# A change to a kernel

A Trainium2 kernel in Tile for eight cores. Each change is traced through the code before it is run; then its result is given, and at the end why.

## The inputs

From the reference program:

~~~python
D_MODEL = 1024
BATCH = 1
SEQ = 256
DEPTH = 2
D_MIX = D_MODEL
GMLP_HEADS = 8
FNET_GROUPS = 8
GMLP_WIDTH = D_MIX // 2
FNET_WIDTH = D_MIX - GMLP_WIDTH
GMLP_HEAD_DIM = GMLP_WIDTH // GMLP_HEADS
FNET_GROUP_DIM = FNET_WIDTH // FNET_GROUPS
CHUNK = 128
IN_COLS = 2 * GMLP_WIDTH + FNET_WIDTH
PEER_HEADS = 8
PEER_KEYS = 128
PEER_EXPERTS = PEER_KEYS * PEER_KEYS
PEER_TOPK = 16
PEER_QDIM = 256
PEER_HALF = PEER_QDIM // 2
PEER_BLOCK = 128
N_MOD = 6
EPS = 1e-6
kernel_name = 'hybrid_gmlp_fnet_peer_adaln'
_drawn_inputs = setup_float32
def setup_float32(seed: int = 0) -> dict:
    key = jax.random.key(0)
    ks = jax.random.split(key, 22)
    def nrm(k, shape, scale):
        return jax.random.normal(k, shape, jnp.float32) * scale
    L, D = DEPTH, D_MODEL
    return {
        'x': nrm(ks[0], (BATCH, SEQ, D), 1.0),
        'c': nrm(ks[1], (BATCH, D), 1.0),
        'mod_w': nrm(ks[2], (L, D, N_MOD * D), D ** -0.5),
        'mod_b': nrm(ks[3], (L, N_MOD * D), 0.02),
        'norm1_g': 1.0 + nrm(ks[4], (L, D), 0.02),
        'w_in': nrm(ks[5], (L, D, IN_COLS), D ** -0.5),
        'gmlp_ws': nrm(ks[6], (L, GMLP_HEADS, CHUNK, CHUNK), CHUNK ** -0.5),
        'gmlp_bs': 1.0 + nrm(ks[7], (L, GMLP_HEADS, CHUNK), 0.02),
        'fnet_w': nrm(ks[8], (L, FNET_GROUPS, FNET_GROUP_DIM, FNET_GROUP_DIM), FNET_GROUP_DIM ** -0.5),
        'fnet_b': nrm(ks[9], (L, FNET_GROUPS, FNET_GROUP_DIM), 0.02),
        'gain_a': 1.0 + nrm(ks[10], (L, GMLP_WIDTH), 0.02),
        'gain_b': 1.0 + nrm(ks[11], (L, FNET_WIDTH), 0.02),
        'w_out': nrm(ks[12], (L, D_MIX, D), D_MIX ** -0.5),
        'norm2_g': 1.0 + nrm(ks[13], (L, D), 0.02),
        'peer_wq': nrm(ks[14], (L, D, PEER_HEADS * PEER_QDIM), D ** -0.5),
        'peer_k1': nrm(ks[15], (L, PEER_HEADS, PEER_KEYS, PEER_HALF), PEER_HALF ** -0.5),
        'peer_k2': nrm(ks[16], (L, PEER_HEADS, PEER_KEYS, PEER_HALF), PEER_HALF ** -0.5),
        'peer_u': nrm(ks[17], (L, PEER_EXPERTS, D), D ** -0.5),
        'peer_v': nrm(ks[18], (L, PEER_EXPERTS, D), PEER_HEADS ** -0.5),
        'final_g': 1.0 + nrm(ks[19], (D,), 0.02),
    }
def setup_float32(seed=0):
    import zlib
    import numpy as np
    out = dict(_drawn_inputs(seed))
    spreads = {}
    factors = {'gmlp_bs': 12.944,
     'gain_a': 10.27,
     'gain_b': 9.858,
     'final_g': 22.987,
     'fnet_b': 2.849,
     'norm2_g': 13.752}
    for name, (base, spread) in spreads.items():
        noise = np.random.default_rng([zlib.crc32(name.encode()), seed]).standard_normal(out[name].shape)
        drawn = base * np.exp(spread * noise) if base else spread * noise
        out[name] = __import__('jax').numpy.asarray(drawn.astype(out[name].dtype))
    for name, factor in factors.items():
        out[name] = (out[name] * factor).astype(out[name].dtype)
    return out
def setup_inputs():
    return {k: jnp.asarray(v).astype(jnp.bfloat16) for k, v in setup_float32(0).items()}
~~~

## The kernel

This version passes the check below. Parts that the changes do not touch are left out, as marked.

~~~python
import math
import numpy as np
from concourse import mybir
import concourse.bass as bass
AF = mybir.ActivationFunctionType
OP = mybir.AluOpType
AX = mybir.AxisListType
BF = mybir.dt.bfloat16
F16 = mybir.dt.float16
F32 = mybir.dt.float32
U16 = mybir.dt.uint16
I32 = mybir.dt.int32
G8 = [list(range(8))]
EPS = 1e-6
def input_shard_spec():
    A = ("core_a", "core_b", "hbm")
    return {
        "gmlp_ws": (None, A, None, None),
        "gmlp_bs": (None, A, None),
        "fnet_w": (None, A, None, None),
        "fnet_b": (None, A, None),
        "peer_wq": (None, None, A),
# ... lines 23 to 27 left out
def _constants():
# ... lines 29 to 33 left out
    a2 = 2 * np.pi * np.outer(d, d) / 64.0
# ... lines 35 to 37 left out
    iota = np.tile(127 - np.arange(128)[None], (128, 1))
# ... lines 39 to 42 left out
BLOCKS = ((0, 2, 16), (2, 8, 5), (8, 16, 1))
NCAND = sum((a1 - a0) * nb for a0, a1, nb in BLOCKS)
def _tags():
    keys = np.tile(127 - np.arange(128), 2)
    pairs = np.concatenate([(255 - (16 * np.arange(a0, a1)[:, None] + np.arange(nb)[None])).ravel()
                            for a0, a1, nb in BLOCKS])
    return np.tile(np.concatenate([keys, pairs])[None], (128, 1)).astype(np.int32)
def kernel(tc, ins, outs):
    nc = tc.nc
    V, S, P, T, SY = nc.vector, nc.scalar, nc.gpsimd, nc.tensor, nc.sync
    E = mybir.EngineType
    cdram = nc.inline_tensor(_constants(), name="kconst")
    tdram = nc.inline_tensor(_tags(), name="ktags")
    SYNC = mybir.DependencyInfo(mybir.DependencyClass.Sync, mybir.DependencyReason.DATA)
    import contextlib
    with contextlib.ExitStack() as es:
        cp = es.enter_context(tc.sbuf_pool(name="cp", bufs=1))
        wk = es.enter_context(tc.sbuf_pool(name="wk", bufs=1))
        stg = es.enter_context(tc.sbuf_pool(name="stg", bufs=8))
        uvp = es.enter_context(tc.sbuf_pool(name="uvp", bufs=16))
# ... lines 63 to 66 left out
        def ps(shape, dt=F32, tag="m"):
            pool = {"t": pt, "m": pm, "o": po}[tag]
            return pool.tile(shape, dt, name="ps_" + tag, tag=tag)
        def coll(dst, src, pat, kind):
            with tc.collective(replica_groups=G8, shared_outs=[dst], sems=1) as cc:
                (r,) = cc.sems
                inc = cc.remote_dma_broadcast_einops(dst, src, remote_sem=r, **{kind: pat})
                cc.wait_inc(r, inc, acquire=[dst])
        def warm(n):
            pw = ps([128, 512], F32, "o")
            for _ in range(n):
                T.matmul(pw[:], dmw[:, 0:128], dmw[:], start=True, stop=True)
        paced = []
        def bulk(dst, src, depth=3, after=None):
            d = SY.dma_start(dst, src)
            if after is not None:
                tc.add_manual_dep(d.ins, after.ins.name, SYNC, reason="leave the queues to an exchange")
            if len(paced) >= depth:
                tc.add_manual_dep(d.ins, paced[-depth].ins.name, SYNC, reason="pace weight loads")
            paced.append(d)
        crow = cp.tile([8, 128], BF, name="crow")
        S.dma_start(crow[:], ins["c"][0].rearrange("(c p) -> c p", p=128))
        pida = S.partition_id()
        kc = cp.tile([128, 1536], F16, name="kc")
        SY.dma_start(kc[:, 0:512], cdram[:, 0:512])
        xin = wk.tile([128, 2, 1024], BF, name="xin", tag="at")
        for j in range(2):
            SY.dma_start(xin[:, j, :], ins["x"][0, 128 * j:128 * j + 128, :])
        pid = SY.partition_id()
        dmw = cp.tile([128, 512], BF, name="dmw")
        V.memset(dmw[:], 1.0)
        dmy = cp.tile([128, 4], F32, name="dmy")
        V.memset(dmy[:], 1.0)
        def table(func):
            S.activation(dmy[:, 0:1], dmy[:, 1:2], func)
        mw = [ins["mod_w"][l].rearrange("(c p) n -> p c n", p=128) for l in range(2)]
        wma = wk.tile([128, 8, 256], BF, name="wma", tag="gr", bufs=2)
        S.dma_start(wma[:], mw[0][:, :, bass.ds(pida * 256, 256)])
        table(AF.Gelu)
        id16, iota16, mask16 = kc[:, 0:128], kc[:, 128:256], kc[:, 256:384]
        rev16 = kc[:, 240:256]
        cd16 = kc[0:64, 384:512]
        csn = kc[:, 512:1536].rearrange("p (q c s) -> p q c s", q=2, c=2)
        rowa = cp.tile([28, 128], BF, name="rowa")
        rowb = cp.tile([42, 128], BF, name="rowb")
        P.memset(rowb[:], 0.0)
        P.dma_start(rowa[0:16, :], ins["norm1_g"][:].rearrange("l (c p) -> (l c) p", p=128))
        P.dma_start(rowb[0:16, :], ins["norm2_g"][:].rearrange("l (c p) -> (l c) p", p=128))
        P.dma_start(rowb[16:32, 0:64], ins["gain_a"][:].rearrange("l (c p) -> (l c) p", p=64))
        P.dma_start(rowb[16:32, 64:128], ins["gain_b"][:].rearrange("l (c p) -> (l c) p", p=64))
        P.dma_start(rowb[32:40, :], ins["final_g"][:].rearrange("(c p) -> c p", p=128))
        P.dma_start(rowb[40:42, 64:128], ins["fnet_b"][:].rearrange("l o p -> (l o) p"))
        tags = cp.tile([128, 256 + NCAND], I32, name="tags")
        SY.dma_start(rowa[16:18, :], ins["mod_b"][0, bass.ds(pid * 256, 256)].rearrange("(m p) -> m p", p=128))
        SY.dma_start(rowa[18:22, :], ins["mod_b"][0, bass.ds(pid * 512 + 2048, 512)].rearrange("(m p) -> m p", p=128))
        SY.dma_start(rowa[22:28, :], ins["mod_b"][1, bass.ds(pid * 768, 768)].rearrange("(m p) -> m p", p=128))
        win, wsr, k1r, k2r, fwr, bsr, wq, wout = {}, {}, {}, {}, {}, {}, {}, {}
        def load_small(l):
            win[l] = wk.tile([128, 8, 192], BF, name="win", tag="win")
            for q in (2, 1, 0):
                SY.dma_start(win[l][:, :, q * 64:(q + 1) * 64],
                             ins["w_in"][l].rearrange("(c p) n -> p c n", p=128)[:, :, bass.ds(pid * 64 + q * 512, 64)])
                if q == 2:
                    fwr[l] = cp.tile([64, 64], BF, name=f"fwr{l}")
                    SY.dma_start(fwr[l][:], ins["fnet_w"][l, 0])
            k1r[l] = cp.tile([128, 128], BF, name=f"k1r{l}")
            k2r[l] = cp.tile([128, 128], BF, name=f"k2r{l}")
            wsr[l] = cp.tile([128, 128], BF, name=f"wsr{l}")
            SY.dma_start(wsr[l][:], ins["gmlp_ws"][l, 0])
            bsr[l] = cp.tile([1, 128], BF, name=f"bsr{l}")
            SY.dma_start(bsr[l][:], ins["gmlp_bs"][l])
        def load_k(l):
            SY.dma_start(k1r[l][:], ins["peer_k1"][l, 0])
            SY.dma_start(k2r[l][:], ins["peer_k2"][l, 0])
        def load_q(l):
            wq[l] = wk.tile([128, 8, 256], BF, name="wq", tag="wq")
            for h in range(2):
                bulk(wq[l][:, 4 * h:4 * h + 4, :],
                     ins["peer_wq"][l, 512 * h:512 * h + 512, :].rearrange("(c p) n -> p c n", p=128))
        def load_wout(l):
            wout[l] = wk.tile([128, 8, 1024], BF, name="wout", tag="wout")
            for c in range(0, 1024, 256):
                for h in range(2):
                    bulk(wout[l][64 * h:64 * h + 64, :, c:c + 256],
                         ins["w_out"][l, 512 * h:512 * h + 512, c:c + 256].rearrange("(r p) d -> p r d", p=64), 3 + (l == 0))
        rawu, vv = {}, {}
        def load_u(l, e0=0, e1=16, after=None):
            for e in range(e0, e1):
                raw = stg.tile([128, 1024], BF, name="stg", tag="stg")
                bulk(raw[:], ins["peer_u"][l, e * 128:(e + 1) * 128, :], 3, after if e == e0 else None)
                rawu.setdefault(l, []).append(raw)
        def load_v(l, e0=0, e1=16):
            for e in range(e0, e1):
                t = uvp.tile([128, 1024], BF, name="vv", tag="vv")
                bulk(t[:], ins["peer_v"][l, e * 128:(e + 1) * 128, :])
                vv.setdefault(l, []).append(t)
        wmb, wm1 = [], []
        def load_mod0(after):
            for h in range(2):
                t = wk.tile([128, 4, 512], BF, name="wmb", tag=("w", "gs")[h], bufs=2)
                for q in range(2):
                    bulk(t[:, 2 * q:2 * q + 2], mw[0][:, 4 * h + 2 * q:4 * h + 2 * q + 2, bass.ds(pid * 512 + 2048, 512)],
                         4, None if h or q else after)
                wmb.append(t)
        def load_mod1():
            for k in range(8):
                t = stg.tile([128, 1024], BF, name="stg", tag="stg")
                bulk(t[:, 0:768], mw[1][:, k, bass.ds(pid * 768, 768)])
                wm1.append(t)
        load_small(0)
        SY.dma_start(kc[:, 512:1536], cdram[:, 512:1536])
        xown = cp.tile([32, 1024], BF, name="xown")
        for j in range(2):
            SY.dma_start(xown[16 * j:16 * j + 16, :], ins["x"][0, bass.ds(pid * 16 + 128 * j, 16), :])
        eps = cp.tile([128, 1], F32, name="eps")
        V.memset(eps[:], EPS)
        onb = cp.tile([128, 128], BF, name="onb")
        V.memset(onb[:], 1.0)
        mhalf = cp.tile([128, 2], F32, name="mhalf")
        V.memset(mhalf[:], -0.5)
        idb = cp.tile([128, 128], BF, name="idb")
        V.tensor_copy(idb[:], id16)
        mkb = cp.tile([128, 128], BF, name="mkb")
        V.tensor_copy(mkb[:], mask16)
        iox = cp.tile([128, 128, 8], BF, name="iox")
        P.tensor_copy(iox[:], iota16.unsqueeze(2).to_broadcast([128, 128, 8]))
        warm(6)
        prc = ps([128, 8], BF, "t")
        T.transpose(prc[:], crow[:], idb[0:8, 0:8])
        ccol = cp.tile([128, 8], F32, name="ccol")
        V.tensor_copy(ccol[:], prc[:])
        th = cp.tile([128, 8], F32, name="th")
        S.activation(th[:], ccol[:], AF.Tanh, scale=0.5)
        V.tensor_scalar(th[:], th[:], 0.5, 0.5, OP.mult, OP.add)
        V.tensor_tensor(th[:], th[:], ccol[:], OP.mult)
        sc2 = cp.tile([128, 8, 2], BF, name="sc2")
        V.tensor_copy(sc2[:, :, 0], th[:])
        V.tensor_tensor(sc2[:, :, 1], th[:], sc2[:, :, 0], OP.subtract)
        modlast = []
        def do_mod(name, n, lhs, bias):
            pmod = ps([128, n, 2], F32, "t")
            for m in range(n):
                for k in range(8):
                    T.matmul(pmod[:, m, :], lhs(k, m), sc2[:, k, :], start=(k == 0), stop=(k == 7))
            mo = cp.tile([128, n], F32, name="mo" + name)
            V.tensor_tensor(mo[:], pmod[:, :, 0], bias, OP.add)
            last = V.tensor_tensor(mo[:], mo[:], pmod[:, :, 1], OP.add)
            ma = cp.tile([128, 8, n], F32, name="ma" + name)
            modlast.append(last)
            coll(ma[:], mo[:], "R p f -> S p R f", "repeat")
            return ma[:].rearrange("p r m -> p (r m)")
        def scale1(name, m, g):
            a = cp.tile([128, 8], F32, name=name)
            V.scalar_tensor_tensor(a[:], m, 1.0, g, OP.add, OP.mult)
            return a[:]
        ssq = cp.tile([128, 2], F32, name="ssq")
        junk = wk.tile([128, 2, 1024], BF, name="junk", tag="w", bufs=2)
        r0 = cp.tile([128, 2], F32, name="r0")
        def rstd(dst, src, scale):
            V.tensor_scalar(dst, src, scale, EPS, OP.mult, OP.add)
            P.tensor_tensor(dst, dst, mhalf[:, 0:dst.shape[1]], OP.pow)
        xn = wk.tile([128, 2, 1024], F16, name="xn", tag="gs", bufs=2)
        def x_norm(j):
            S.activation(junk[:, j, :], xin[:, j, :], AF.Square, accum_out=ssq[:, j:j + 1])
            rstd(r0[:, j:j + 1], ssq[:, j:j + 1], 1.0 / 1024)
            return lambda: V.tensor_scalar(xn[:, j, :], xin[:, j, :], r0[:, j:j + 1], None, OP.mult)
        wsT, kT, wfc, uT, prep = {}, {}, {}, {}, {}
        def prep_small(l):
            pmx = ps([64, 2, 64], F32, "t")
            for q in range(2):
                T.matmul(pmx[:, q, :], cd16[:, q * 64:(q + 1) * 64], fwr[l][:], start=True, stop=True)
            mx = cp.tile([64, 128], F16, name=f"mx{l}")
            V.tensor_copy(mx[:], pmx[:].rearrange("p q e -> p (q e)"))
            wfT = wk.tile([64, 8, 128], BF, name="wfT")
            for g in range(2):
                pw = ps([64, 4, 128], BF, "t")
                for k in range(4):
                    T.transpose(pw[:, k, :], win[l][:, 4 * g + k, 128:192], idb[:])
                (V.tensor_copy if g else S.copy)(wfT[:, 4 * g:4 * g + 4], pw[:])
            prep[l] = (wfT, mx)
        def prep_w1(l):
            p1 = ps([128, 128], BF, "t")
            T.transpose(p1[:], wsr[l][:], idb[:])
            w1 = cp.tile([128, 128], BF, name=f"w1{l}")
            V.tensor_copy(w1[:], p1[:])
            wsT[l] = w1[:]
        def prep_small2(l):
            wfT, mx = prep[l]
            wfc[l] = cp.tile([128, 8, 128], F16, name=f"wfc{l}")
            for g in range(2):
                pf = ps([128, 4, 128], F32, "m")
                for k in range(4):
                    T.matmul(pf[:, k, :], wfT[:, g * 4 + k, :], mx[:], start=True, stop=True)
                (V.tensor_copy if g and not l else S.copy)(wfc[l][:, g * 4:g * 4 + 4, :], pf[:])
        def prep_k(l):
            p2 = ps([128, 2, 128], BF, "t")
            for i, src in enumerate((k1r[l], k2r[l])):
                T.transpose(p2[:, i, :], src[:], idb[:])
            w2 = cp.tile([128, 2, 128], BF, name=f"w2{l}")
            V.tensor_copy(w2[:], p2[:])
            kT[l] = (w2[:, 0, :], w2[:, 1, :])
        pend = []
        def u_turn(l, n):
            lst = uT.setdefault(l, [])
            for e in range(len(lst), min(16, len(lst) + n)):
                pu = ps([128, 8, 128], BF, "t")
                for c in range(8):
                    T.transpose(pu[:, c, :], rawu[l][e][:, c * 128:(c + 1) * 128], idb[:])
                lst.append(uvp.tile([128, 8, 128], BF, name="uT", tag="uT"))
                pend.append((lst[-1], pu))
        def u_out(engines):
            for e in engines:
                if pend:
                    t, pu = pend.pop(0)
                    (S.copy if e == "a" else V.tensor_copy)(t[:], pu[:])
        def prep_u(l, n, engines="a"):
            for i in range(n):
                u_turn(l, 1)
                u_out(engines[i % len(engines)])
        def bc(ap, n):
            return ap.unsqueeze(2).to_broadcast([128, 8, n])
        def bct(ap):
            return ap.unsqueeze(1).to_broadcast([128, 8, ap.shape[1]])
        def token_rms(scale, lhs, src, act):
            n = src.shape[2]
            sq = wk.tile([128, 8, 32], BF, name="sq", tag="sq")
            if act:
                for c in range(0, 8, 8 * 16 // n):
                    c1 = c + 8 * 16 // n
                    S.activation(sq[:, c:c1, 0:n], src[:, c:c1], AF.Square)
            else:
                V.tensor_tensor(sq[:, :, 0:n], src, src, OP.mult)
            pss = ps([128, n], F32, "m")
            for c in range(8):
                T.matmul(pss[:], lhs, sq[:, c, 0:n], start=(c == 0), stop=(c == 7))
            rr = wk.tile([128, 32], F32, name="rr", tag="rr", bufs=2)
            S.activation(rr[:, 0:n], pss[:], AF.Abs_reciprocal_sqrt, bias=eps[:], scale=scale)
            return rr[:, 0:n]
        xT = cp.tile([128, 8, 32], F32, name="xT")
        hlast = []
        def norm_mod(hg, a, b, t0, n):
            xv = xT[:, :, t0:t0 + n]
            xa = wk.tile([128, 8, 32], F32, name="xa", tag="xa")
            P.tensor_tensor(xa[:, :, 0:n], xv, bc(a, n), OP.mult)
            rr = token_rms(1.0 / 1024, onb[:], xv, True)
            table(AF.Gelu)
            V.tensor_tensor(xa[:, :, 0:n], xa[:, :, 0:n], bct(rr), OP.mult)
            h = wk.tile([128, 8, 32], F16, name="hown", tag="hown", bufs=2)
            hlast.append(V.tensor_tensor(h[:, :, 0:n], xa[:, :, 0:n], bc(b, n), OP.add))
            coll(hg, h[:, :, 0:n], "R p c t -> S p c R t", "repeat")
        def residual(pout, g, t0=0, n=32, c0=0, nc_=8):
            tmp = wk.tile([128, 8, 32], F32, name="rtmp", tag="rtmp", bufs=2)
            xv = xT[:, c0:c0 + nc_, t0:t0 + n]
            V.tensor_tensor(tmp[:, 0:nc_, 0:n], pout, g.unsqueeze(2).to_broadcast([128, nc_, n]), OP.mult)
            V.tensor_tensor(xv, xv, tmp[:, 0:nc_, 0:n], OP.add)
        def mixer(l, hc, hall, g1, turns, late_mod=None):
            uG = wk.tile([64, 256], F32, name="uG", tag="uG")
            vG = wk.tile([128, 2, 64], F32, name="vG", tag="vG")
            fF = wk.tile([128, 2, 128], F16, name="fF", tag="fF")
            vN = wk.tile([128, 2, 64], F16, name="vN", tag="vN")
            st = wk.tile([128, 2, 6], F32, name="st", tag="st")
            ag = wk.tile([128, 2, 2], F32, name="ag", tag="ag")
            rv = wk.tile([128, 2], F32, name="rv", tag="rv")
            yT = wk.tile([128, 256], F16, name="yT", tag="yT")
            def ychunks(p0, j0, nj):
                return yT[p0:p0 + 64, :].rearrange("p (s j i) -> p j s i", s=8, j=2)[:, j0:j0 + nj]
            def schunks(ap, nj):
                return ap.rearrange("p (j s i) -> p j s i", j=nj, s=8)
            def z(js, gate, late_prep=None):
                j0, nj = js[0], len(js)
                sl = slice(j0, j0 + nj)
                c0, c1 = 128 * j0, 128 * (j0 + nj)
                pv = ps([128, nj, 64], F32, "m")
                pf = ps([128, nj, 128], F32, "m")
                pu = ps([64, 128 * nj], F32, "m")
                for j in js:
                    for k in range(8):
                        T.matmul(pv[:, j - j0, :], hc(k, j), win[l][:, k, 64:128], start=(k == 0), stop=(k == 7))
                S.activation(vG[:, sl], pv[:], AF.Gelu)
                for j in js:
                    V.bn_stats(st[:, j, :], vG[:, j, :])
                for j in js:
                    V.bn_aggr(ag[:, j, :], st[:, j, :])
                rstd(rv[:, sl], ag[:, sl, 1], 1.0)
                def z_u():
                    for k in range(8):
                        T.matmul(pu[:], win[l][:, k, 0:64], hall(k) if nj == 2 else hc(k, j0), start=(k == 0), stop=(k == 7))
                    S.activation(uG[:, c0:c1], pu[:], AF.Gelu)
                def z_f():
                    for j in js:
                        for k in range(8):
                            T.matmul(pf[:, j - j0, :], hc(k, j), wfc[l][:, k, :], start=(k == 0), stop=(k == 7))
                    S.copy(fF[:, sl], pf[:])
                if late_prep:
                    z_u()
                    late_prep()
                    z_f()
                else:
                    z_f()
                    z_u()
                for j in js:
                    V.tensor_scalar(vN[:, j, :], vG[:, j, :], ag[:, j, 0:1], rv[:, j:j + 1], OP.subtract, OP.mult)
                if not gate:
                    return
                if late_prep:
                    spatial()
                    fourier()
                else:
                    fourier()
                    spatial()
            def spatial():
                pa = ps([64, 256], F32, "m")
                for j in range(2):
                    o = pa[:, 128 * j:128 * j + 128]
                    T.matmul(o, onb[0:1, 0:64], bsr[l][:], start=True, stop=False)
                    T.matmul(o, vN[:, j, :], wsT[l], start=False, stop=True)
                V.tensor_tensor(ychunks(0, 0, 2), schunks(pa[:], 2), schunks(uG[:], 2), OP.mult)
            def fourier():
                pb = ps([128, 256], F32, "m")
                i = 0
                for ch in range(2):
                    for q in range(2):
                        T.matmul(pb[64:128, :], fF[:, ch, q * 64:(q + 1) * 64], csn[:, q, ch, :], start=(i == 0), stop=(i == 3))
                        i += 1
                S.activation(ychunks(64, 0, 2), schunks(pb[64:128, :], 2), AF.Identity, bias=fb[l])
                table(AF.Abs_reciprocal_sqrt)
            def rest():
                yr = wk.tile([128, 8, 32], F16, name="yr", tag="yr")
# ... lines 395 to 403 left out
                yg = wk.tile([128, 8, 32], F32, name="yg", tag="yg")
                P.tensor_tensor(yg[:], yr[:], bc(gain[l], 32), OP.mult)
                rr = token_rms(1.0 / 512, mkb[:], yr[:], False)
                yn = wk.tile([128, 8, 32], F16, name="yn", tag="yn")
# ... lines 408 to 424 left out
        def peer(l, a2, b2, g2, fill, plan, look=0, mid=()):
            hg = wk.tile([128, 8, 8, 32], F16, name="hg", tag="hg")
            norm_mod(hg[:], a2, b2, 0, 32)
            def hc(k, j):
                return hg[:, k, :, 16 * j:16 * j + 16]
            def hall(k):
                return hg[:, k].rearrange("p r t -> p (r t)")
# ... lines 432 to 434 left out
            def scores(j, a):
                T.matmul(pk[j][:, a, :], qTs[j][:, a], kT[l][a], start=True, stop=True)
            for j in range(2):
# ... lines 438 to 444 left out
                qT = wk.tile([128, 2, 128], F16, name="qT", tag="qT", bufs=2)
# ... lines 446 to 448 left out
            at = wk.tile([128, 16, 256], BF, name="at", tag="at")
            def dense(g):
                prep_u(l, min(16, 2 * g + 2 + look) - len(uT.setdefault(l, [])))
                pa = ps([128, 2, 256], F32, "m")
                for i in range(2):
                    for k in range(8):
                        T.matmul(pa[:, i, :], uT[l][2 * g + i][:, k, :], hall(k), start=(k == 0), stop=(k == 7))
                S.activation(at[:, 2 * g:2 * g + 2, :], pa[:], AF.Gelu)
            d = {}
            lists = {}
            def top16(dst, src, tmp, n):
                for q in range(n):
                    V.max(dst[q][:, 0:8], src[q])
                for q in range(n):
                    V.match_replace(tmp[q], dst[q][:, 0:8], src[q], -3.0e38)
                for q in range(n):
                    V.max(dst[q][:, 8:16], tmp[q])
            def low(ap):
                return ap.bitcast(U16).rearrange("p (k two) -> p k two", two=2)[:, :, 0]
            sel = {}
            def select_a(j):
                key = wk.tile([128, 2, 128], F32, name="key", tag="key", bufs=2)
                V.scalar_tensor_tensor(key[:].rearrange("p a n -> p (a n)").bitcast(I32),
                                       pk[j][:].rearrange("p a n -> p (a n)").bitcast(I32),
                                       -128, tags[:, 0:256], OP.bitwise_and, OP.bitwise_or)
                tmp = wk.tile([128, 2, 128], F32, name="tkt", tag="tkt", bufs=2)
                v12 = wk.tile([128, 2, 16], F32, name="v12", tag="v12", bufs=2)
                top16([v12[:, a, :] for a in range(2)], [key[:, a, :] for a in range(2)], [tmp[:, a, :] for a in range(2)], 2)
                sel[j] = v12
            def select_b(j):
                v12 = sel[j]
                cand = wk.tile([128, NCAND], F32, name="cand", tag="cand", bufs=2)
# ... lines 481 to 487 left out
                i12 = wk.tile([128, 2, 16], U16, name="i12", tag="i12", bufs=2)
# ... lines 489 to 492 left out
                sc = wk.tile([128, 16], F32, name="sc", tag="sc", bufs=2)
                ctmp = wk.tile([128, NCAND], F32, name="ctmp", tag="ctmp", bufs=2)
                top16([sc], [cand[:]], [ctmp[:]], 1)
                mh = wk.tile([128, 1], F32, name="mh", tag="mh", bufs=2)
                V.tensor_scalar(mh[:], sc[:, 0:1], -0.5, None, OP.mult)
                sel[j] = (sc, mh)
                ab = wk.tile([128, 2, 16], U16, name="ab", tag="ab", bufs=2)
                V.tensor_scalar(ab[:, 0, :], low(sc[:]), 4, 15, OP.logical_shift_right, OP.bitwise_and)
                V.tensor_scalar(ab[:, 1, :], low(sc[:]), 15, None, OP.bitwise_and)
                eq = wk.tile([128, 2, 16, 16], BF, name="eq", tag="eq", bufs=2)
# ... lines 503 to 505 left out
                pr2 = wk.tile([128, 2, 16, 16], BF, name="pr2", tag="pr2", bufs=2)
                V.tensor_tensor(pr2[:], eq[:], i12[:].unsqueeze(2).to_broadcast([128, 2, 16, 16]), OP.mult)
                lst = wk.tile([128, 48], BF, name="lst", tag="lst", bufs=2)
# ... lines 509 to 511 left out
            def tanh(j):
                sc, mh = sel[j]
                d[j] = wk.tile([128, 2, 16], F32, name="d", tag="d", bufs=2)
                S.activation(d[j][:, 0, :], sc[:], AF.Tanh, bias=mh[:], scale=0.5)
            def weights(j):
                lst = lists[j]
                den = wk.tile([128, 1], F32, name="den", tag="den", bufs=2)
                V.tensor_scalar(d[j][:, 1, :], d[j][:, 0, :], -1.0, 1.0, OP.mult, OP.add)
                V.reciprocal(d[j][:, 1, :], d[j][:, 1, :])
                V.scalar_tensor_tensor(d[j][:, 0, :], d[j][:, 0, :], 1.0, d[j][:, 1, :], OP.add, OP.mult, accum_out=den[:])
                V.reciprocal(den[:], den[:])
                V.tensor_scalar(lst[:, 32:48], d[j][:, 0, :], den[:], None, OP.mult)
                lr = wk.tile([16, 3, 8, 16], BF, name="lr", tag="lr", bufs=2)
                coll(lr[:], lst[:].rearrange("p (q k) -> p q k", q=3), "R (S i) q k -> S i q R k", "rearrange")
                lists[j] = lr
            lts = {}
            def columns(j):
                plt = ps([128, 3, 16], BF, "t")
                for q in range(3):
                    T.transpose(plt[:, q, :], lists[j][:, q].rearrange("i r k -> i (r k)"), idb[0:16, 0:16])
                lts[j] = wk.tile([128, 3, 16], BF, name="lt", tag="lt", bufs=2)
                S.copy(lts[j][:], plt[:])
            grs, ohs, gss = {}, {}, {}
            def onehots(j, h):
                def ltb(q):
                    return lts[j][:, q, 8 * h:8 * h + 8].unsqueeze(1).to_broadcast([128, 128, 8])
                o1 = wk.tile([128, 128, 8], BF, name="o1", tag="o1", bufs=4)
                V.tensor_tensor(o1[:], iox[:], ltb(0), OP.is_equal)
                o2 = wk.tile([128, 128, 8], BF, name="o2", tag="o2", bufs=2)
                V.tensor_tensor(o2[:], iox[:], ltb(1), OP.is_equal)
                V.tensor_tensor(o1[:], o1[:], ltb(2), OP.mult)
                ohs[j, h] = (o1, o2)
            def gates(j, h):
                o1, o2 = ohs[j, h]
                if h == 0:
                    gss[j] = wk.tile([128, 128, 16], BF, name="gs", tag="gs", bufs=2)
                gs = gss[j]
                for g in range(2):
                    pg = ps([128, 4, 128], F32, "m")
                    for i in range(4):
                        t = 4 * g + i
                        T.matmul(pg[:, i, :], o2[:, :, t], o1[:, :, t], start=True, stop=True)
                    S.copy(gs[:, :, 8 * h + 4 * g:8 * h + 4 * g + 4].rearrange("p e t -> p t e"), pg[:])
                if h == 1:
                    gr = wk.tile([128, 8, 16, 16], BF, name="gr", tag="gr", bufs=2)
                    coll(gr[:].rearrange("p r e t -> p r (e t)"), gs[:].rearrange("p (s e) t -> p s (e t)", s=8),
                         "R p S f -> S p R f", "rearrange")
                    grs[j] = gr
            ws = {}
            def weigh(j):
                w = wk.tile([128, 16, 8, 16], BF, name="w", tag="w", bufs=2)
                av = at[:].rearrange("p e (r j t) -> p j e r t", j=2, t=16)[:, j]
                gv = grs[j][:].rearrange("p r e t -> p e r t")
                for e in range(0, 16, 4):
                    V.tensor_tensor(w[:, e:e + 4], gv[:, e:e + 4], av[:, e:e + 4], OP.mult)
                ws[j] = w
            sds, rcs, paccs = {}, {}, {}
            def values(j, c):
                if c == 0:
                    sds[j] = wk.tile([128, 8, 8, 16], BF, name="sd", tag="sd", bufs=2)
                sd = sds[j]
                if c % 4 == 0:
                    paccs[j] = ps([128, 4, 128], F32, "o")
                pacc = paccs[j]
                for e in range(16):
                    T.matmul(pacc[:, c % 4, :], vv[l][e][:, c * 128:(c + 1) * 128],
                             ws[j][:, e].rearrange("p r t -> p (r t)"), start=(e == 0), stop=(e == 15))
                if c % 4 == 3:
                    (V.tensor_copy if c == 7 else S.copy)(sd[:, :, c - 3:c + 1, :], pacc[:].rearrange("p c (s t) -> p s c t", t=16))
            def reduce_out(j):
                rcs[j] = wk.tile([128, 8, 128], BF, name="rc", tag="rc", bufs=2)
                coll(rcs[j][:], sds[j][:].rearrange("p s c t -> p s (c t)"), "R p S f -> S p R f", "rearrange")
            def add_out(j):
                psum = ps([128, 128], F32, "m")
                for r in range(8):
                    T.matmul(psum[:], idb[:], rcs[j][:, r, :], start=(r == 0), stop=(r == 7))
                residual(psum[:].rearrange("p (c t) -> p c t", t=16), g2(), 16 * j, 16)
            select_a(0)
            select_b(0)
            steps = {"d": dense, "s": lambda j: [scores(j, a) for a in range(2)], "a": select_a, "b": select_b, "e": tanh, "w": weights, "c": columns, "o": lambda n: onehots(n // 2, n % 2),
                     "g": lambda n: gates(n // 2, n % 2), "W": weigh, "V": lambda n: values(n // 10, n % 10), "R": reduce_out,
                     "A": add_out, "F": fill, "M": lambda n: mid[n](), "T": lambda n: table(AF.Abs_reciprocal_sqrt)}
            for step in plan.split():
                steps[step[0]](int(step[1:]))
        warm(6)
        xn0 = x_norm(0)
        pra = ps([128, 28], BF, "t")
        T.transpose(pra[:], rowa[:], idb[0:28, 0:28])
        cola = cp.tile([128, 28], F32, name="cola")
        V.tensor_copy(cola[:], pra[:])
        n1g = {l: cola[:, 8 * l:8 + 8 * l] for l in range(2)}
        xn0()
        mA = do_mod("a", 2, lambda k, m: wma[:, k, m * 128:(m + 1) * 128], cola[:, 16:18])
        xn1 = x_norm(1)
        load_mod0(modlast[0])
        load_wout(0)
        load_k(0)
        load_u(0, 0, 3)
        load_q(0)
        bulk(tags[:], tdram[:, :])
        load_u(0, 3, 5)
        xn1()
        pxT = [ps([128, 4, 256], F16, "m") for _ in range(2)]
        for j in range(2):
            for c in range(8):
                T.transpose(pxT[c // 4][:, c % 4, j * 128:(j + 1) * 128], xn[:, j, c * 128:(c + 1) * 128], id16)
            warm(2)
        a10 = scale1("a10", mA[:, 8:16], n1g[0])
        hT0 = wk.tile([128, 8, 256], F16, name="hT0", tag="hg")
        for c in range(8):
            src = pxT[c // 4][:, c % 4, :]
            if c < 4:
                V.tensor_scalar(hT0[:, c, :], src, a10[:, c:c + 1], mA[:, c:c + 1], OP.mult, OP.add)
            else:
                S.activation(hT0[:, c, :], src, AF.Identity, bias=mA[:, c:c + 1], scale=a10[:, c:c + 1])
        prep_small(0)
        colb = cp.tile([128, 42], F32, name="colb")
        def prep_0():
            prep_w1(0)
            prep_small2(0)
            prb = ps([128, 42], BF, "t")
            T.transpose(prb[:], rowb[:], idb[0:42, 0:42])
            V.tensor_copy(colb[:], prb[:])
        n2g = {l: colb[:, 8 * l:8 + 8 * l] for l in range(2)}
        gain = {l: colb[:, 16 + 8 * l:24 + 8 * l] for l in range(2)}
        fg = colb[:, 32:40]
        fb = {l: colb[64:128, 40 + l:41 + l] for l in range(2)}
        mods = {}
        def mod_b():
            m = do_mod("b", 4, lambda k, m: wmb[k // 4][:, k % 4, m * 128:(m + 1) * 128], cola[:, 18:22])
            mods[0] = dict(g1=m[:, 0:8], b2=m[:, 8:16], g2=m[:, 24:32], s2=m[:, 16:24])
            pxo = ps([128, 8, 32], BF, "t")
            for c in range(8):
                T.transpose(pxo[:, c, :], xown[:, c * 128:(c + 1) * 128], idb[0:32, 0:32])
            V.tensor_copy(xT[:], pxo[:])
        def mod_1():
            mods["m1"] = do_mod("c", 6, lambda k, m: wm1[k][:, m * 128:(m + 1) * 128], cola[:, 22:28])
        def mod_1b():
            m = mods["m1"]
            mods[1] = dict(b1=m[:, 0:8], g1=m[:, 16:24], b2=m[:, 24:32], g2=m[:, 40:48],
                           a1=scale1("a11", m[:, 8:16], n1g[1]), a2=scale1("a21", m[:, 32:40], n2g[1]))
        def prep_1():
            prep_small(1)
        def prep_1b():
            prep_w1(1)
            prep_small2(1)
        z, rest = mixer(0, lambda k, j: hT0[:, k, 128 * j:128 * j + 128], lambda k: hT0[:, k, :],
                        lambda: mods[0]["g1"], (0, 2), mod_b)
        z((0, 1), True, prep_0)
        rest()
        def fill0(i):
            if i == 1:
                load_u(0, 5, 8, hlast[-1])
                load_v(0, 0, 4)
                load_u(0, 8, 16)
                load_v(0, 4, 16)
                load_small(1)
                load_k(1)
                warm(4)
                prep_u(0, 2, "va")
                prep_k(0)
                load_mod1()
                load_q(1)
                load_wout(1)
                load_u(1)
            else:
                u_turn(1, 2)
        h1 = []
        def h1_early():
            h1.append(wk.tile([128, 2, 8, 8, 16], F16, name="hg", tag="hg"))
            norm_mod(h1[0][:, 0], mods[1]["a1"], mods[1]["b1"], 0, 16)
        mix1 = []
        def z_early():
            mix1.extend(mixer(1, lambda k, j: h1[0][:, j, k].rearrange("p r i -> p (r i)"), None, lambda: mods[1]["g1"], (2, 1)))
            def late():
                prep_1b()
                table(AF.Abs_reciprocal_sqrt)
            mix1[0]((0,), False, late)
        ofs, oalls = [], []
        ob = wk.tile([64, 1024], BF, name="ob", tag="ob")
        def final_norm(j):
            xv = xT[:, :, 16 * j:16 * j + 16]
            xa = wk.tile([128, 8, 16], F32, name="xa", tag="xa")
            P.tensor_tensor(xa[:], xv, bc(fg, 16), OP.mult)
            rr = token_rms(1.0 / 1024, onb[:], xv, True)
            if j:
                warm(3)
            of = wk.tile([128, 8, 16], BF, name="of", tag="of", bufs=2)
            V.tensor_tensor(of[:], xa[:], bct(rr), OP.mult)
            ofs.append(of)
        def final_out(j):
            p0, p1 = 32 * j, 32 * j + 16
            pf = [ps([64, 4, 128], BF, "t") for _ in range(2)]
            for c in range(8):
                T.transpose(pf[c // 4][p0:p1, c % 4, :], ofs[j][:, c, :], idb[:])
            V.tensor_copy(ob[p0:p1, 0:512], pf[0][p0:p1].rearrange("p c d -> p (c d)"))
            S.copy(ob[p0:p1, 512:1024], pf[1][p0:p1].rearrange("p c d -> p (c d)"))
            if not j:
                oalls.append(wk.tile([64, 8, 1024], BF, name="oall", tag="wout"))
            oall = oalls[0][p0:p1]
            coll(oall, ob[p0:p1, :], "R p f -> S p R f", "repeat")
            SY.dma_start(outs[0][0, 128 * j:128 * j + 128, :].rearrange("(r p) d -> p r d", p=16), oall)
        a20 = scale1("a20", mods[0]["s2"], n2g[0])
        peer(0, a20, mods[0]["b2"], lambda: mods[0]["g2"], fill0,
             "d0 s1 e0 w0 d1 a1 b1 d2 d3 c0 e1 o0 w1 o1 d4 g0 d5 c1 g1 d6 o2 o3 d7 W0 g2 g3 T0 V00 V01 V02 V03 W1 V04 V05 V06 M0 V07 R0 "
             "V10 V11 V12 M1 V13 A0 V14 M4 V15 M2 V16 V17 R1 M5 A1 F2", 2,
             (mod_1, mod_1b, prep_1, None, h1_early, z_early))
        load_v(1)
        norm_mod(h1[0][:, 1], mods[1]["a1"], mods[1]["b1"], 16, 16)
        u_out("v")
        u_turn(1, 1)
        u_out("v")
        warm(1)
        def fill1(i):
            if i == 4:
                return warm(5)
            prep_k(1)
            warm(4)
            prep_u(1, 3, "vav")
        mix1[0]((1,), True)
        mix1[1]()
        peer(1, mods[1]["a2"], mods[1]["b2"], lambda: mods[1]["g2"],
             fill1,
             "d0 s1 e0 w0 d1 a1 b1 d2 d3 c0 e1 o0 w1 o1 d4 d5 c1 g0 g1 o2 o3 d6 d7 W0 g2 g3 T0 V00 V01 V02 V03 W1 V04 V05 V06 V07 R0 "
             "V10 V11 A0 V12 M0 V13 M1 V14 V15 V16 V17 R1 F4 A1", 2, (lambda: final_norm(0), lambda: final_out(0)))
        final_norm(1)
        final_out(1)
~~~

## The check

Each version is built for the chip and then run in the instruction-level simulator with its race detector on. The run must end, and the outputs must be finite and agree with the reference within bounds. A version can fail by a data race, a semaphore race, a deadlock, NaN or inf, wrong values, a read of memory that it has not written, or a refusal by the build. The simulator fills memory that was never written with NaN and refuses most reads of bytes that still belong to an earlier tile. Tile gives a tile its slot at its first write; tiles of one tag take their slots in the order in which the code first writes them, while other ready work may be reordered; a deadlock over slots is found when the kernel is built. The race detector takes semaphore waits and drains, with what follows from them, as order. Queue order serves between TensorE's matmuls and transposes, except in the row-tile case below; on another engine it does not order a compute instruction's write after an earlier compute instruction's read, whatever the distance. It also counts as data races, when nothing orders them, two engines on one PSUM bank and 32-partition quadrant, reads included; two matmuls from different row tiles of one tiling mode into one bank and quadrant; and two Pool instructions in which different Q7 cores both read or both write the same 16 partitions, the cores being counted from each operand's start partition. A wait on an engine's compute instruction covers its earlier compute instructions. Most reads of SBUF or PSUM bytes last written under another tensor's name are refused, padding included.

## Change 1, to the kernel above

~~~diff
--- before.py
+++ after.py
@@ -119,7 +119,8 @@
         tags = cp.tile([128, 256 + NCAND], I32, name="tags")
         SY.dma_start(rowa[16:18, :], ins["mod_b"][0, bass.ds(pid * 256, 256)].rearrange("(m p) -> m p", p=128))
         SY.dma_start(rowa[18:22, :], ins["mod_b"][0, bass.ds(pid * 512 + 2048, 512)].rearrange("(m p) -> m p", p=128))
-        SY.dma_start(rowa[22:28, :], ins["mod_b"][1, bass.ds(pid * 768, 768)].rearrange("(m p) -> m p", p=128))
+        SY.dma_start(rowa[22:24, :], ins["mod_b"][1, bass.ds(pid * 256, 256)].rearrange("(m p) -> m p", p=128))
+        SY.dma_start(rowa[24:28, :], ins["mod_b"][1, bass.ds(pid * 512 + 2048, 512)].rearrange("(m p) -> m p", p=128))
         win, wsr, k1r, k2r, fwr, bsr, wq, wout = {}, {}, {}, {}, {}, {}, {}, {}
         def load_small(l):
             win[l] = wk.tile([128, 8, 192], BF, name="win", tag="win")
@@ -160,19 +161,19 @@
                 t = uvp.tile([128, 1024], BF, name="vv", tag="vv")
                 bulk(t[:], ins["peer_v"][l, e * 128:(e + 1) * 128, :])
                 vv.setdefault(l, []).append(t)
-        wmb, wm1 = [], []
-        def load_mod0(after):
+        wmb = {0: [], 1: []}
+        def load_mod_b(l, tags_, after=None):
             for h in range(2):
-                t = wk.tile([128, 4, 512], BF, name="wmb", tag=("w", "gs")[h], bufs=2)
+                t = wk.tile([128, 4, 512], BF, name="wmb", tag=tags_[h], bufs=2)
                 for q in range(2):
-                    bulk(t[:, 2 * q:2 * q + 2], mw[0][:, 4 * h + 2 * q:4 * h + 2 * q + 2, bass.ds(pid * 512 + 2048, 512)],
-                         4, None if h or q else after)
-                wmb.append(t)
-        def load_mod1():
-            for k in range(8):
-                t = stg.tile([128, 1024], BF, name="stg", tag="stg")
-                bulk(t[:, 0:768], mw[1][:, k, bass.ds(pid * 768, 768)])
-                wm1.append(t)
+                    bulk(t[:, 2 * q:2 * q + 2], mw[l][:, 4 * h + 2 * q:4 * h + 2 * q + 2, bass.ds(pid * 512 + 2048, 512)],
+                         4 - l, None if h or q else after)
+                wmb[l].append(t)
+        def load_mod_a1():
+            t = wk.tile([128, 8, 256], BF, name="wma1", tag="wma1")
+            for h in range(2):
+                bulk(t[:, 4 * h:4 * h + 4], mw[1][:, 4 * h:4 * h + 4, bass.ds(pid * 256, 256)])
+            return t
         load_small(0)
         SY.dma_start(kc[:, 512:1536], cdram[:, 512:1536])
         xown = cp.tile([32, 1024], BF, name="xown")
@@ -336,28 +337,34 @@
                 j0, nj = js[0], len(js)
                 sl = slice(j0, j0 + nj)
                 c0, c1 = 128 * j0, 128 * (j0 + nj)
-                pv = ps([128, nj, 64], F32, "m")
-                pf = ps([128, nj, 128], F32, "m")
-                pu = ps([64, 128 * nj], F32, "m")
+                pv = [ps([128, 64], F32, "m") for j in js]
+                ks = (0, 1, 5, 2, 6, 3, 4, 7)
+                for k in ks:
+                    for j in js:
+                        T.matmul(pv[j - j0][:], hc(k, j), win[l][:, k, 64:128], start=(k == ks[0]), stop=(k == ks[-1]))
                 for j in js:
-                    for k in range(8):
-                        T.matmul(pv[:, j - j0, :], hc(k, j), win[l][:, k, 64:128], start=(k == 0), stop=(k == 7))
-                S.activation(vG[:, sl], pv[:], AF.Gelu)
+                    S.activation(vG[:, j], pv[j - j0][:], AF.Gelu)
                 for j in js:
                     V.bn_stats(st[:, j, :], vG[:, j, :])
                 for j in js:
                     V.bn_aggr(ag[:, j, :], st[:, j, :])
                 rstd(rv[:, sl], ag[:, sl, 1], 1.0)
                 def z_u():
+                    pu = ps([64, 128 * nj], F32, "m")
                     for k in range(8):
                         T.matmul(pu[:], win[l][:, k, 0:64], hall(k) if nj == 2 else hc(k, j0), start=(k == 0), stop=(k == 7))
                     S.activation(uG[:, c0:c1], pu[:], AF.Gelu)
                 def z_f():
+                    pf = ps([128, nj, 128], F32, "m")
                     for j in js:
                         for k in range(8):
                             T.matmul(pf[:, j - j0, :], hc(k, j), wfc[l][:, k, :], start=(k == 0), stop=(k == 7))
                     S.copy(fF[:, sl], pf[:])
-                if late_prep:
+                if late_prep and nj == 2:
+                    late_prep()
+                    z_u()
+                    z_f()
+                elif late_prep:
                     z_u()
                     late_prep()
                     z_f()
@@ -576,8 +583,14 @@
                 for e in range(16):
                     T.matmul(pacc[:, c % 4, :], vv[l][e][:, c * 128:(c + 1) * 128],
                              ws[j][:, e].rearrange("p r t -> p (r t)"), start=(e == 0), stop=(e == 15))
-                if c % 4 == 3:
-                    (V.tensor_copy if c == 7 else S.copy)(sd[:, :, c - 3:c + 1, :], pacc[:].rearrange("p c (s t) -> p s c t", t=16))
+                def out(fn, a, b):
+                    fn(sd[:, :, c - c % 4 + a:c - c % 4 + b, :], pacc[:, a:b].rearrange("p c (s t) -> p s c t", t=16))
+                if c == 3:
+                    out(S.copy, 0, 4)
+                elif c == 6:
+                    out(S.copy, 0, 3)
+                elif c == 7:
+                    out(V.tensor_copy, 3, 4)
             def reduce_out(j):
                 rcs[j] = wk.tile([128, 8, 128], BF, name="rc", tag="rc", bufs=2)
                 coll(rcs[j][:], sds[j][:].rearrange("p s c t -> p s (c t)"), "R p S f -> S p R f", "rearrange")
@@ -601,9 +614,9 @@
         V.tensor_copy(cola[:], pra[:])
         n1g = {l: cola[:, 8 * l:8 + 8 * l] for l in range(2)}
         xn0()
+        xn1 = x_norm(1)
         mA = do_mod("a", 2, lambda k, m: wma[:, k, m * 128:(m + 1) * 128], cola[:, 16:18])
-        xn1 = x_norm(1)
-        load_mod0(modlast[0])
+        load_mod_b(0, ("w", "gs"), modlast[0])
         load_wout(0)
         load_k(0)
         load_u(0, 0, 3)
@@ -611,19 +624,20 @@
         bulk(tags[:], tdram[:, :])
         load_u(0, 3, 5)
         xn1()
-        pxT = [ps([128, 4, 256], F16, "m") for _ in range(2)]
+        pxT = [ps([128, 4, 256], F16, "m"), ps([128, 1, 256], F16, "o"), ps([128, 3, 256], F16, "m")]
+        def px(c):
+            return pxT[0][:, c] if c < 4 else pxT[1][:, 0] if c == 4 else pxT[2][:, c - 5]
         for j in range(2):
-            for c in range(8):
-                T.transpose(pxT[c // 4][:, c % 4, j * 128:(j + 1) * 128], xn[:, j, c * 128:(c + 1) * 128], id16)
+            for c in (0, 5, 1, 6, 2, 7, 3, 4):
+                T.transpose(px(c)[:, j * 128:(j + 1) * 128], xn[:, j, c * 128:(c + 1) * 128], id16)
             warm(2)
         a10 = scale1("a10", mA[:, 8:16], n1g[0])
         hT0 = wk.tile([128, 8, 256], F16, name="hT0", tag="hg")
         for c in range(8):
-            src = pxT[c // 4][:, c % 4, :]
-            if c < 4:
-                V.tensor_scalar(hT0[:, c, :], src, a10[:, c:c + 1], mA[:, c:c + 1], OP.mult, OP.add)
+            if c < 5:
+                V.tensor_scalar(hT0[:, c, :], px(c), a10[:, c:c + 1], mA[:, c:c + 1], OP.mult, OP.add)
             else:
-                S.activation(hT0[:, c, :], src, AF.Identity, bias=mA[:, c:c + 1], scale=a10[:, c:c + 1])
+                S.activation(hT0[:, c, :], px(c), AF.Identity, bias=mA[:, c:c + 1], scale=a10[:, c:c + 1])
         prep_small(0)
         colb = cp.tile([128, 42], F32, name="colb")
         def prep_0():
@@ -637,19 +651,23 @@
         fg = colb[:, 32:40]
         fb = {l: colb[64:128, 40 + l:41 + l] for l in range(2)}
         mods = {}
+        def mod_g(l, bias):
+            m = do_mod(f"b{l}", 4, lambda k, m: wmb[l][k // 4][:, k % 4, m * 128:(m + 1) * 128], bias)
+            mods[l] = dict(g1=m[:, 0:8], b2=m[:, 8:16], g2=m[:, 24:32], s2=m[:, 16:24])
         def mod_b():
-            m = do_mod("b", 4, lambda k, m: wmb[k // 4][:, k % 4, m * 128:(m + 1) * 128], cola[:, 18:22])
-            mods[0] = dict(g1=m[:, 0:8], b2=m[:, 8:16], g2=m[:, 24:32], s2=m[:, 16:24])
+            mod_g(0, cola[:, 18:22])
             pxo = ps([128, 8, 32], BF, "t")
             for c in range(8):
                 T.transpose(pxo[:, c, :], xown[:, c * 128:(c + 1) * 128], idb[0:32, 0:32])
             V.tensor_copy(xT[:], pxo[:])
+        wma1 = []
+        def loads_1():
+            load_mod_b(1, ("gs", "gs"))
+            load_u(1)
         def mod_1():
-            mods["m1"] = do_mod("c", 6, lambda k, m: wm1[k][:, m * 128:(m + 1) * 128], cola[:, 22:28])
+            mods["a1"] = do_mod("a1", 2, lambda k, m: wma1[0][:, k, m * 128:(m + 1) * 128], cola[:, 22:24])
         def mod_1b():
-            m = mods["m1"]
-            mods[1] = dict(b1=m[:, 0:8], g1=m[:, 16:24], b2=m[:, 24:32], g2=m[:, 40:48],
-                           a1=scale1("a11", m[:, 8:16], n1g[1]), a2=scale1("a21", m[:, 32:40], n2g[1]))
+            mods["a11"] = scale1("a11", mods["a1"][:, 8:16], n1g[1])
         def prep_1():
             prep_small(1)
         def prep_1b():
@@ -670,16 +688,16 @@
                 warm(4)
                 prep_u(0, 2, "va")
                 prep_k(0)
-                load_mod1()
+                wma1.append(load_mod_a1())
                 load_q(1)
                 load_wout(1)
-                load_u(1)
             else:
                 u_turn(1, 2)
+                warm(3)
         h1 = []
         def h1_early():
             h1.append(wk.tile([128, 2, 8, 8, 16], F16, name="hg", tag="hg"))
-            norm_mod(h1[0][:, 0], mods[1]["a1"], mods[1]["b1"], 0, 16)
+            norm_mod(h1[0][:, 0], mods["a11"], mods["a1"][:, 0:8], 0, 16)
         mix1 = []
         def z_early():
             mix1.extend(mixer(1, lambda k, j: h1[0][:, j, k].rearrange("p r i -> p (r i)"), None, lambda: mods[1]["g1"], (2, 1)))
@@ -691,21 +709,24 @@
         ob = wk.tile([64, 1024], BF, name="ob", tag="ob")
         def final_norm(j):
             xv = xT[:, :, 16 * j:16 * j + 16]
-            xa = wk.tile([128, 8, 16], F32, name="xa", tag="xa")
-            P.tensor_tensor(xa[:], xv, bc(fg, 16), OP.mult)
-            rr = token_rms(1.0 / 1024, onb[:], xv, True)
-            if j:
-                warm(3)
             of = wk.tile([128, 8, 16], BF, name="of", tag="of", bufs=2)
-            V.tensor_tensor(of[:], xa[:], bct(rr), OP.mult)
-            ofs.append(of)
+            V.tensor_tensor(of[:], xv, bc(fg, 16), OP.mult)
+            sq = wk.tile([128, 8, 32], BF, name="sq", tag="sq")
+            S.activation(sq[:, :, 0:16], xv, AF.Square)
+            ofs.append((of, sq))
         def final_out(j):
+            of, sq = ofs[j]
             p0, p1 = 32 * j, 32 * j + 16
+            pss = ps([64, 1], F32, "m")
+            for c in range(8):
+                T.matmul(pss[p0:p1, :], sq[:, c, 0:16], onb[:, 0:1], start=(c == 0), stop=(c == 7))
+            rr = wk.tile([64, 1], F32, name="rrf", tag="rrf", bufs=2)
+            S.activation(rr[p0:p1, :], pss[p0:p1, :], AF.Abs_reciprocal_sqrt, bias=eps[p0:p1, :], scale=1.0 / 1024)
             pf = [ps([64, 4, 128], BF, "t") for _ in range(2)]
             for c in range(8):
-                T.transpose(pf[c // 4][p0:p1, c % 4, :], ofs[j][:, c, :], idb[:])
-            V.tensor_copy(ob[p0:p1, 0:512], pf[0][p0:p1].rearrange("p c d -> p (c d)"))
-            S.copy(ob[p0:p1, 512:1024], pf[1][p0:p1].rearrange("p c d -> p (c d)"))
+                T.transpose(pf[c // 4][p0:p1, c % 4, :], of[:, c, :], idb[:])
+            V.tensor_scalar(ob[p0:p1, 0:512], pf[0][p0:p1].rearrange("p c d -> p (c d)"), rr[p0:p1, :], None, OP.mult)
+            S.activation(ob[p0:p1, 512:1024], pf[1][p0:p1].rearrange("p c d -> p (c d)"), AF.Copy, scale=rr[p0:p1, :])
             if not j:
                 oalls.append(wk.tile([64, 8, 1024], BF, name="oall", tag="wout"))
             oall = oalls[0][p0:p1]
@@ -713,14 +734,15 @@
             SY.dma_start(outs[0][0, 128 * j:128 * j + 128, :].rearrange("(r p) d -> p r d", p=16), oall)
         a20 = scale1("a20", mods[0]["s2"], n2g[0])
         peer(0, a20, mods[0]["b2"], lambda: mods[0]["g2"], fill0,
-             "d0 s1 e0 w0 d1 a1 b1 d2 d3 c0 e1 o0 w1 o1 d4 g0 d5 c1 g1 d6 o2 o3 d7 W0 g2 g3 T0 V00 V01 V02 V03 W1 V04 V05 V06 M0 V07 R0 "
+             "d0 s1 e0 w0 d1 a1 b1 d2 d3 c0 e1 o0 w1 o1 d4 g0 d5 c1 g1 d6 o2 o3 d7 W0 g2 g3 M3 T0 V00 V01 V02 V03 W1 V04 V05 V06 M0 V07 R0 "
              "V10 V11 V12 M1 V13 A0 V14 M4 V15 M2 V16 V17 R1 M5 A1 F2", 2,
-             (mod_1, mod_1b, prep_1, None, h1_early, z_early))
+             (mod_1, mod_1b, prep_1, loads_1, h1_early, z_early))
         load_v(1)
-        norm_mod(h1[0][:, 1], mods[1]["a1"], mods[1]["b1"], 16, 16)
+        norm_mod(h1[0][:, 1], mods["a11"], mods["a1"][:, 0:8], 16, 16)
+        u_out("v")
+        mod_g(1, cola[:, 24:28])
         u_out("v")
         u_turn(1, 1)
-        u_out("v")
         warm(1)
         def fill1(i):
             if i == 4:
@@ -730,7 +752,8 @@
             prep_u(1, 3, "vav")
         mix1[0]((1,), True)
         mix1[1]()
-        peer(1, mods[1]["a2"], mods[1]["b2"], lambda: mods[1]["g2"],
+        a21 = scale1("a21", mods[1]["s2"], n2g[1])
+        peer(1, a21, mods[1]["b2"], lambda: mods[1]["g2"],
              fill1,
              "d0 s1 e0 w0 d1 a1 b1 d2 d3 c0 e1 o0 w1 o1 d4 d5 c1 g0 g1 o2 o3 d6 d7 W0 g2 g3 T0 V00 V01 V02 V03 W1 V04 V05 V06 V07 R0 "
              "V10 V11 A0 V12 M0 V13 M1 V14 V15 V16 V17 R1 F4 A1", 2, (lambda: final_norm(0), lambda: final_out(0)))
~~~

### Trace

1. The hunks in order.
- `rowa[22:28]` load becomes rows 22:24 and 24:28.
- `load_mod0`/`load_mod1` become `load_mod_b(l, tags_)` and `load_mod_a1`. Layer 1 uses two tiles of tag "gs" and a new tag "wma1" in `wk`; eight "stg" tiles go.
- `z`: `pv` becomes one "m" bank per j with k in order (0,1,5,2,6,3,4,7); `pu` and `pf` are taken later; `late_prep` leads when nj is 2.
- `values`: evacuation of c 4..7 is split 3+1.
- `x_norm(1)` moves ahead of `do_mod("a")`.
- `pxT`: two "m" tiles and one "o" tile.
- Layer 1's modulation is split into `mod_1` and `mod_g(1)`; `loads_1` sits at M3; the `u_out` order changes.
- `final_norm`/`final_out`: the rms sum becomes a [16,1] column, with new tag "rrf".

2. Modulation indices. Core r holds 256 columns of section 0..2047, chunks 2r and 2r+1. `ma` flattened "p (r m)" therefore gives shift in 0:8 and scale in 8:16. The second part starts at 2048 with four chunks per core: g1 0:8, b2 8:16, s2 16:24, g2 24:32. The old layer 1 read scale 2 at 32:40, and 32-16 is 16. Biases `cola[:, 22:24]` and `24:28` match the two new row loads. The values agree.

3. Names before use. M0 sets `mods["a1"]`, M1 sets `mods["a11"]`, and M4 reads both. `mods[1]["g1"]` sits inside a lambda used by `rest`, and `mix1[1]()` follows `mod_g(1)`. `wma1` is filled in the same branch of `fill0` that held `load_mod1`. The call with i=1 is among left-out lines, but `prep_k(0)` needs it too.

4. Tag "gs", two slots. First writes run: xn, wmb of layer 0, gs0, gs1, then wmb, wmb at M3 (after g3), then layer 1's gs0 and gs1. Can the two new loads block? They wait for the reads of gs0 and gs1 by collectives traced before M3. Layer 1's gates wait for `mod_g(1)`, which is traced before `peer(1)`. No cycle.

5. Tag "stg", eight slots. `load_u(1)` tile 0 follows the transposes of layer 0's tile 8. Tile 8 of layer 1 waits for the transpose of layer 1's tile 0, which F2 issues; tile 15 waits for tile 7's, which the dense steps need. `load_v(1)` behind it is needed only by layer 1's V steps, after those transposes. The pacing edges always point backwards. This closes.

6. `u_out`. F2 leaves two pending. Before: pop, push, pop, one left. After: pop, pop, push, one left. The new `pmod` of tag "t" is written after the first pop is traced, so a slot can come free for it. The later state is unchanged.

7. `z`. Both accumulation groups are open together for js=(0,1): does one start clear the other's bits? Each j has its own tile, and two live tiles never share a bank, so each start touches its own group. All eight k occur once; start falls on 0 and stop on 7. For js=(1,), `pv[j - j0]` is `pv[0]`. With nj=2, `prep_0` writes `wfc[0]` before `z_f` reads it, and `vN` precedes `spatial`.

8. `pxT`. c 0..3 is read by VectorE from the first bank, c=4 by VectorE from the "o" bank, and c 5..7 by ScalarE from the third. `warm(2)` also uses "o" between j=0 and j=1. With one slot (the pool lines are left out), its matmuls would wait for the read of `pxT[1]`, which needs the j=1 transposes. With two slots nothing waits.

9. `values`. For c=6, base 4 gives `sd` 4:7 from `pacc` 0:3; c=7 gives 7:8 from 3:4. ScalarE reads the bank between the matmuls of c=6 and c=7; Tile orders any two engines on one bank within a tensor. The Trainium skill (PSUM) says `first_mm` clears bits, not data, so columns 0..2 survive in any case. Coverage is complete.

10. `final_out`. `pss[p0:p1]` sums eight [128,16] by ones [128,1] products at start partition 0 or 32, a legal column tile. Only written rows are read. `rr` and `eps` are sliced on the same partitions. `sq` has one slot: the second `final_norm` writes it only after `final_out(0)` has read it, and no `token_rms` lies between M0 and M1. VectorE takes one PSUM input plus a pointer scalar; ScalarE takes a pointer scale. Both are accepted operand kinds.

11. Space: the old kernel already uses much, and "wma1" is a fresh tag, [128,8,256] bf16, 4096 bytes. The pages give 224 KiB less 16 KiB of DMA-descriptor scratch, about 208 KiB or 212,992 bytes. Sum per partition, padded to 32 bytes:
- `stg` 8 x 2048 = 16,384; `uvp` has `vv` and `uT`, each 16 x 2048, 65,536. Together 81,920.
- `cp`, new version: kc 3072, dmw 1024, tags 1312, six raw weights 1536, xown 2048, iox 2048, wfc 4096, w2 1024, xT 1024 (17,184), and small tiles about 4,540. Together about 21,730.
- `wk` large tags: at 8192, gr 8192, w 8192, gs 8192, win 3072, wq 4096, wout 16,384, hg 4096, o1 8192, o2 4096, sd 4096, rc 4096. Together 80,896.
- `wk` others: wfT 2048, sq 512, rr 256, xa 1024, hown 1024, rtmp 2048, mixer tiles 4992, qT 1024, key and tkt 4096, cand and ctmp 1152, eq and pr2 4096, lr 1536, ob 2048, of 512, small ones 1408. Together about 27,776.

Old total about 212,290, some 700 bytes under the figure, before any tile in left-out lines.

12. What does the change release? `load_mod1` used "stg" slots, which stay allocated at eight. Dropping `xa` in `final_norm` frees nothing, because `norm_mod` keeps the tag. New: wma1 4096 and rrf 64. Total about 216,450, roughly 3.4 KiB above 212,992. Dropping the padding saves only some hundreds of bytes, so it does not close the gap. Unseen tiles can only add.

13. Weighing. Indices, slots, banks and ordering close in steps 2 to 10. The space sum does not: "wma1" is a separate single-slot tag that shares with nothing, and the printed tiles alone then pass the usable size. The doubt lies in "about 208 KiB", since a larger real allowance would let the version through. The old total's closeness to that figure suggests that the limit is real. The likeliest first failure is the build's allocation of `wk`; otherwise the version should pass.

Verdict before the run: the build refuses it (chance of passing: 40 in 100).

### Result

The version was refused by the build.

~~~text
ValueError: Not enough space for pool "uvp" with 64 kb per partition, max_allocated=0 in MemoryType.SB. There was 60.4375 kb per partition left
Pool allocated at kernel.py:76
~~~

## Trying a fix

Step 12 found this fault. Pool "uvp" needs 64 kb and found 60.4375, a shortfall of 3.5625 kb. The separate tag "wma1" costs 4 kb. Two "stg" tiles, the ring the old layer 1 weights used, can hold those bytes without new space.

~~~diff
--- before.py
+++ after.py
@@ -171,8 +171,10 @@
                 wmb[l].append(t)
         def load_mod_a1():
-            t = wk.tile([128, 8, 256], BF, name="wma1", tag="wma1")
+            parts = []
             for h in range(2):
-                bulk(t[:, 4 * h:4 * h + 4], mw[1][:, 4 * h:4 * h + 4, bass.ds(pid * 256, 256)])
-            return t
+                t = stg.tile([128, 4, 256], BF, name="stg", tag="stg")
+                bulk(t[:], mw[1][:, 4 * h:4 * h + 4, bass.ds(pid * 256, 256)])
+                parts.append(t)
+            return parts
         load_small(0)
         SY.dma_start(kc[:, 512:1536], cdram[:, 512:1536])
@@ -666,5 +668,5 @@
             load_u(1)
         def mod_1():
-            mods["a1"] = do_mod("a1", 2, lambda k, m: wma1[0][:, k, m * 128:(m + 1) * 128], cola[:, 22:24])
+            mods["a1"] = do_mod("a1", 2, lambda k, m: wma1[0][k // 4][:, k % 4, m * 128:(m + 1) * 128], cola[:, 22:24])
         def mod_1b():
             mods["a11"] = scale1("a11", mods["a1"][:, 8:16], n1g[1])
~~~

Removing "wma1" leaves 64.4375 kb for a pool of 64. Each new tile has 2048 bytes, exactly one "stg" slot. The pair waits for layer 0's u tiles 8 and 9, and layer 1's tiles 6 and 7 wait for the reads at M0, which need neither of them, so no cycle arises. Remaining risks are a later allocation above 0.4375 kb and faults that the build had hidden, such as PSUM slots or the column-shaped norm. Chance of passing: 80 in 100.

The patched version passed the check.

The run confirms the space arithmetic: with "wma1" gone, `uvp` fits. The patch cures the fault and keeps the rest of the change; the patched version was not run on a chip. It gives up the weights' own slot: they now wait for layer 0's u tiles 8 and 9, and layer 1's tiles 6 and 7 wait for M0's reads. The pass does not measure the space left or prove each hunk alone.

## Why change 1 failed

All SBUF pools that are open together must fit in one partition, and here each new tag adds its slots in full. Beyond "wma1", tag `rrf` adds 64 bytes, and the split `mo` and `ma` tiles add 32 in `cp` (256 against 224). That growth of 4192 bytes against a shortfall of 3648 means that the previous kernel fitted with 544 spare. It kept layer 1's modulation weights in the eight `stg` slots, which needed no space of their own.

On a chip. The build refuses this version, so no program exists and nothing reaches a chip.

The trace in hindsight. The forecast was right. Steps 11 and 12 decided it, by the cause the message reports.

Step 11, "some 700 bytes under": the message gives 544. Step 12, "New: wma1 4096 and rrf 64", leaves out 32 bytes of `mo` and `ma` growth, and where it has "roughly 3.4 KiB above" the message gives a shortfall of 3.5625 KiB. At a limit of 212,992 the message implies 216,640 in all, against the trace's 216,450: the 32 bytes, and about 160 more.

Step 13's "the build's allocation of `wk`" names the wrong pool: the message names `uvp`, which is opened after `wk`. The limit of "about 208 KiB" was the open doubt, and the result fits it.

The refusal did not test the slots, the ordering or the values argued in steps 2 to 10. The patched version keeps the code of those steps and passed, except that two weight tiles now stand in the "stg" ring. In step 5, layer 1's tile 0 therefore follows layer 0's tile 10, not its tile 8.

To carry over. When a change gives a tile a new tag in a nearly full kernel, add up every SBUF pool that is open together per partition, padding included, and count nothing as freed where another user of the old tag is as large and keeps its slots.
